# Rescheduling the mLSTM head pipeline across engines, and deeper lags with a longer probability ring in the neighbourhood attention

A Trainium2 kernel in raw Bass, reviewed for correctness before it was run.

## The reference

~~~python
import jax, jax.numpy as jnp
from jax import lax
import numpy as np
D_MODEL = 1024
BATCH = 1
SEQ = 1024
DEPTH = 1
DEC_BATCH = 1
DEC_SEQ = 1024
PAST_LEN = 128
GRID_W = 64
MIX_WIDTH = D_MODEL
MLSTM_WIDTH = MIX_WIDTH // 2
MLSTM_HEADS = 4
MLSTM_HEAD_DIM = MLSTM_WIDTH // MLSTM_HEADS
MLSTM_CHUNK = 128
NA_WIDTH = MIX_WIDTH - MLSTM_WIDTH
NA_HEAD_DIM = 64
NA_HEADS = NA_WIDTH // NA_HEAD_DIM
NA_MAX_KH = 8
NA_KW = 16
N_GATE_COLS = 2 * 2 * MLSTM_HEADS
IN_SPLITS = (MLSTM_WIDTH, MLSTM_WIDTH, MLSTM_WIDTH, MLSTM_WIDTH, N_GATE_COLS, NA_WIDTH, NA_WIDTH, NA_WIDTH)
IN_COLS = sum(IN_SPLITS)
IN_SPLIT_POINTS = tuple(int(s) for s in np.cumsum(IN_SPLITS)[:-1])
N_EXPERTS = 16
EC_CAPACITY_FACTOR = 2
D_EXPERT = D_MODEL
N_MOD = 6
RMS_EPS = 1e-6
kernel_name = "hymba_mlstm_natten_ec_encoder"
def rmsnorm(x, g):
    xf = x.astype(jnp.float32)
    y = xf * lax.rsqrt(jnp.mean(xf * xf, axis=-1, keepdims=True) + RMS_EPS)
    return (y * g.astype(jnp.float32)).astype(x.dtype)
def mlstm_chunkwise(q, k, v, log_i, log_f):
    B, H, T, d = q.shape
    L = MLSTM_CHUNK
    nc = T // L
    q = q.astype(jnp.float32).reshape(B, H, nc, L, d)
    k = (k.astype(jnp.float32) * (d ** -0.5)).reshape(B, H, nc, L, d)
    v = v.astype(jnp.float32).reshape(B, H, nc, L, d)
    li = log_i.astype(jnp.float32).reshape(B, H, nc, L)
    lf = log_f.astype(jnp.float32).reshape(B, H, nc, L)
    b = jnp.cumsum(lf, axis=-1)
    g = b[..., -1]
    a = g[..., None] - b + li
    m_loc = jnp.max(a, axis=-1)
    w = jnp.exp(a - m_loc[..., None])
    C_loc = jnp.einsum('bhcs,bhcsv,bhcsk->bhcvk', w, v, k)
    n_loc = jnp.einsum('bhcs,bhcsk->bhck', w, k)
    def step(carry, inp):
        C, n, m = carry
        g_c, m_l, C_l, n_l = inp
        m_new = jnp.maximum(g_c + m, m_l)
        s_old = jnp.exp(g_c + m - m_new)
        s_loc = jnp.exp(m_l - m_new)
        C_new = s_old[..., None, None] * C + s_loc[..., None, None] * C_l
        n_new = s_old[..., None] * n + s_loc[..., None] * n_l
        return (C_new, n_new, m_new), (C, n, m)
    init = (jnp.zeros((B, H, d, d), jnp.float32), jnp.zeros((B, H, d), jnp.float32), jnp.zeros((B, H), jnp.float32))
    xs = (jnp.moveaxis(g, 2, 0), jnp.moveaxis(m_loc, 2, 0), jnp.moveaxis(C_loc, 2, 0), jnp.moveaxis(n_loc, 2, 0))
    _, (C_s, n_s, m_s) = lax.scan(step, init, xs)
    C_s = jnp.moveaxis(C_s, 0, 2)
    n_s = jnp.moveaxis(n_s, 0, 2)
    m_s = jnp.moveaxis(m_s, 0, 2)
    tril = np.tril(np.ones((L, L), dtype=bool))
    Dlog = jnp.where(tril, b[..., :, None] - b[..., None, :] + li[..., None, :], -jnp.inf)
    inter = b + m_s[..., None]
    m_out = jnp.maximum(jnp.max(Dlog, axis=-1), inter)
    S = jnp.einsum('bhcjd,bhcsd->bhcjs', q, k) * jnp.exp(Dlog - m_out[..., None])
    s_int = jnp.exp(inter - m_out)
    num = jnp.einsum('bhcjs,bhcsv->bhcjv', S, v) + s_int[..., None] * jnp.einsum('bhcvk,bhcjk->bhcjv', C_s, q)
    den = jnp.sum(S, axis=-1) + s_int * jnp.einsum('bhck,bhcjk->bhcj', n_s, q)
    h = num / jnp.maximum(jnp.abs(den), jnp.exp(-m_out))[..., None]
    return h.reshape(B, H, T, d)
def neighbourhood_attention(q, k, v, rel_bias):
    B, T, H, d = q.shape
    rows = T // GRID_W
    kh = min(NA_MAX_KH, rows)
    qg = q.reshape(B, rows, GRID_W, H, d)
    kg = k.reshape(B, rows, GRID_W, H, d)
    vg = v.reshape(B, rows, GRID_W, H, d)
    cols = np.arange(GRID_W)
    col_start = np.clip(cols - NA_KW // 2, 0, GRID_W - NA_KW)
    col_idx = col_start[:, None] + np.arange(NA_KW)[None, :]
    dc_idx = col_idx - cols[:, None] + (NA_KW - 1)
    bias_c = rel_bias[:, :, dc_idx]
    scale = d ** -0.5
    def row_fn(r):
        r0 = jnp.clip(r - kh // 2, 0, rows - kh)
        k_rows = lax.dynamic_slice_in_dim(kg, r0, kh, axis=1)
        v_rows = lax.dynamic_slice_in_dim(vg, r0, kh, axis=1)
        k_win = k_rows[:, :, col_idx]
        v_win = v_rows[:, :, col_idx]
        q_r = lax.dynamic_index_in_dim(qg, r, axis=1, keepdims=False)
        s = jnp.einsum('bchd,bicjhd->bhcij', q_r, k_win).astype(jnp.float32) * scale
        dr_idx = r0 + jnp.arange(kh) - r + (NA_MAX_KH - 1)
        bias = jnp.take(bias_c, dr_idx, axis=1).transpose(0, 2, 1, 3)
        s = s + bias[None].astype(jnp.float32)
        p = jax.nn.softmax(s.reshape(B, H, GRID_W, kh * NA_KW), axis=-1).reshape(B, H, GRID_W, kh, NA_KW)
        return jnp.einsum('bhcij,bicjhd->bchd', p.astype(v.dtype), v_win)
    out = lax.map(row_fn, jnp.arange(rows))
    return out.transpose(1, 0, 2, 3, 4).reshape(B, T, H * d)
def token_mixer(h, w_in, b_gates, g_mlstm, na_rel_bias, w_out):
    B, T, _ = h.shape
    proj = h @ w_in
    q_m, k_m, v_m, o_m, gates, q_n, k_n, v_n = jnp.split(proj, IN_SPLIT_POINTS, axis=-1)
    to_heads = lambda t: t.reshape(B, T, MLSTM_HEADS, MLSTM_HEAD_DIM).transpose(0, 2, 1, 3)
    q_m, k_m, v_m = to_heads(q_m), to_heads(k_m), to_heads(v_m)
    gt = gates.astype(jnp.float32).reshape(B, T, 2, 2, MLSTM_HEADS) + b_gates.astype(jnp.float32)
    gt = jnp.transpose(gt, (2, 3, 0, 4, 1))
    h_fwd = mlstm_chunkwise(q_m, k_m, v_m, gt[0, 0], jax.nn.log_sigmoid(gt[0, 1]))
    flip = lambda t: jnp.flip(t, axis=2)
    h_bwd = flip(mlstm_chunkwise(flip(q_m), flip(k_m), flip(v_m), jnp.flip(gt[1, 0], axis=-1),
                                 jnp.flip(jax.nn.log_sigmoid(gt[1, 1]), axis=-1)))
    hm = (h_fwd + h_bwd).transpose(0, 2, 1, 3)
    hm = hm * lax.rsqrt(jnp.mean(hm * hm, axis=-1, keepdims=True) + RMS_EPS) * g_mlstm.astype(jnp.float32)
    hm = (hm.reshape(B, T, MLSTM_WIDTH) * jax.nn.sigmoid(o_m.astype(jnp.float32))).astype(h.dtype)
    to_na = lambda t: t.reshape(B, T, NA_HEADS, NA_HEAD_DIM)
    hn = neighbourhood_attention(to_na(q_n), to_na(k_n), to_na(v_n), na_rel_bias)
    return jnp.concatenate([hm, hn.astype(h.dtype)], axis=-1) @ w_out
def expert_choice_moe(h, w_router, w_gate, w_up, w_down):
    B, T, D = h.shape
    n = B * T
    xf = h.reshape(n, D)
    aff = jax.nn.softmax((xf @ w_router).astype(jnp.float32), axis=-1)
    cap = EC_CAPACITY_FACTOR * n // N_EXPERTS
    gate, idx = lax.top_k(aff.T, cap)
    xe = xf[idx]
    hid = jax.nn.silu(jnp.einsum('ecd,edf->ecf', xe, w_gate)) * jnp.einsum('ecd,edf->ecf', xe, w_up)
    ye = jnp.einsum('ecf,efd->ecd', hid, w_down) * gate[..., None].astype(h.dtype)
    y = jnp.zeros_like(xf).at[idx.reshape(-1)].add(ye.reshape(-1, D))
    return y.reshape(B, T, D)
def encoder_layer(x, c, w_ada, b_ada, g_pre_mix, g_post_mix, w_in, b_gates, g_mlstm, na_rel_bias, w_out,
                  g_pre_ffn, g_post_ffn, w_router, w_expert_gate, w_expert_up, w_expert_down):
    B = x.shape[0]
    mod = (jax.nn.silu(c) @ w_ada + b_ada).reshape(B, N_MOD, D_MODEL)[:, :, None, :]
    shift1, scale1, gate1, shift2, scale2, gate2 = [mod[:, i] for i in range(N_MOD)]
    h = rmsnorm(x, g_pre_mix) * (1 + scale1) + shift1
    x = x + gate1 * rmsnorm(token_mixer(h, w_in, b_gates, g_mlstm, na_rel_bias, w_out), g_post_mix)
    h = rmsnorm(x, g_pre_ffn) * (1 + scale2) + shift2
    x = x + gate2 * rmsnorm(expert_choice_moe(h, w_router, w_expert_gate, w_expert_up, w_expert_down), g_post_ffn)
    return x
def trunk(x, c, w_ada, b_ada, g_pre_mix, g_post_mix, w_in, b_gates, g_mlstm, na_rel_bias, w_out,
          g_pre_ffn, g_post_ffn, w_router, w_expert_gate, w_expert_up, w_expert_down):
    for l in range(DEPTH):
        x = encoder_layer(x, c, w_ada[l], b_ada[l], g_pre_mix[l], g_post_mix[l], w_in[l], b_gates[l], g_mlstm[l],
                          na_rel_bias[l], w_out[l], g_pre_ffn[l], g_post_ffn[l], w_router[l],
                          w_expert_gate[l], w_expert_up[l], w_expert_down[l])
    return x
def setup_inputs(seed: int = 0) -> dict:
    key = jax.random.key(seed)
    ks = jax.random.split(key, 24)
    nrm = lambda k, shape, s: jax.random.normal(k, shape, jnp.float32) * s
    gain = lambda k, shape: 1.0 + 0.05 * jax.random.normal(k, shape, jnp.float32)
    b_i = nrm(ks[10], (DEPTH, 2, MLSTM_HEADS), 0.1)
    b_f = jnp.linspace(3.0, 6.0, MLSTM_HEADS) + nrm(ks[11], (DEPTH, 2, MLSTM_HEADS), 0.1)
    return {
        'x_prompt': nrm(ks[0], (BATCH, SEQ, D_MODEL), 1.0),
        'x_sample': nrm(ks[1], (DEC_BATCH, DEC_SEQ, D_MODEL), 1.0),
        'c_prompt': nrm(ks[2], (BATCH, D_MODEL), 1.0),
        'c_sample': nrm(ks[3], (DEC_BATCH, D_MODEL), 1.0),
        'w_ada': nrm(ks[4], (DEPTH, D_MODEL, N_MOD * D_MODEL), 0.5 * D_MODEL ** -0.5),
        'b_ada': nrm(ks[5], (DEPTH, N_MOD * D_MODEL), 0.01),
        'g_pre_mix': gain(ks[6], (DEPTH, D_MODEL)),
        'g_post_mix': gain(ks[7], (DEPTH, D_MODEL)),
        'w_in': nrm(ks[8], (DEPTH, D_MODEL, IN_COLS), D_MODEL ** -0.5),
        'b_gates': jnp.stack([b_i, b_f], axis=2),
        'g_mlstm': gain(ks[12], (DEPTH, MLSTM_HEADS, MLSTM_HEAD_DIM)),
        'na_rel_bias': nrm(ks[13], (DEPTH, NA_HEADS, 2 * NA_MAX_KH - 1, 2 * NA_KW - 1), 0.1),
        'w_out': nrm(ks[14], (DEPTH, MIX_WIDTH, D_MODEL), MIX_WIDTH ** -0.5),
        'g_pre_ffn': gain(ks[15], (DEPTH, D_MODEL)),
        'g_post_ffn': gain(ks[16], (DEPTH, D_MODEL)),
        'w_router': nrm(ks[17], (DEPTH, D_MODEL, N_EXPERTS), D_MODEL ** -0.5),
        'w_expert_gate': nrm(ks[18], (DEPTH, N_EXPERTS, D_MODEL, D_EXPERT), D_MODEL ** -0.5),
        'w_expert_up': nrm(ks[19], (DEPTH, N_EXPERTS, D_MODEL, D_EXPERT), D_MODEL ** -0.5),
        'w_expert_down': nrm(ks[20], (DEPTH, N_EXPERTS, D_EXPERT, D_MODEL), D_EXPERT ** -0.5),
    }
def reference(x_prompt, x_sample, c_prompt, c_sample, w_ada, b_ada, g_pre_mix, g_post_mix, w_in, b_gates,
              g_mlstm, na_rel_bias, w_out, g_pre_ffn, g_post_ffn, w_router, w_expert_gate, w_expert_up,
              w_expert_down):
    y_prompt = trunk(x_prompt, c_prompt, w_ada, b_ada, g_pre_mix, g_post_mix, w_in, b_gates, g_mlstm, na_rel_bias,
                     w_out, g_pre_ffn, g_post_ffn, w_router, w_expert_gate, w_expert_up, w_expert_down)
    y_sample = trunk(x_sample, c_sample, w_ada, b_ada, g_pre_mix, g_post_mix, w_in, b_gates, g_mlstm, na_rel_bias,
                     w_out, g_pre_ffn, g_post_ffn, w_router, w_expert_gate, w_expert_up, w_expert_down)
    return (y_prompt, y_sample)
_drawn_inputs = setup_inputs
def setup_inputs(seed=0):
    import zlib
    import numpy as np
    out = dict(_drawn_inputs(seed))
    spreads = {}
    factors = {'g_post_ffn': 4.048}
    for name, (base, spread) in spreads.items():
        noise = np.random.default_rng([zlib.crc32(name.encode()), seed]).standard_normal(out[name].shape)
        drawn = base * np.exp(spread * noise) if base else spread * noise
        out[name] = __import__('jax').numpy.asarray(drawn.astype(out[name].dtype))
    for name, factor in factors.items():
        out[name] = (out[name] * factor).astype(out[name].dtype)
    return out
~~~

## The kernel before

This version passed the check below.

Parts that the change does not touch are left out, as marked.

~~~python
import numpy as np
import concourse.bass as bass
from concourse import mybir
from contextlib import ExitStack
F32 = mybir.dt.float32
F32R = mybir.dt.float32r
U32 = mybir.dt.uint32
ALU = mybir.AluOpType
ACT = mybir.ActivationFunctionType
AX = mybir.AxisListType
P = 128
GROUPS = 2
SEQ = 1024
D = 1024
KC = D // P
TT = SEQ // P
HALF = 512
BANKS = 8
EPS = 1e-6
N_MOD = 6
M_HEADS = 4
M_DIM = 128
MW = M_HEADS * M_DIM
A_HEADS = 8
A_DIM = 64
GRID_W = 64
N_EXPERTS = 16
CAP = 2 * SEQ // N_EXPERTS
GATES = 4 * M_HEADS
NEG = -1e30
ONE = 1
SHIFT1, SCALE1, GATE1, SHIFT2, SCALE2, GATE2 = range(N_MOD)
class Space:
# ... lines 34 to 57 left out
    def sb(self, name, shape, dt=F32):
        return self.ctx.enter_context(self.nc.sbuf_tensor(f"{self.stage}_{name}", shape, dt))
    def ps(self, name, shape, dt=F32):
        return self.ctx.enter_context(self.nc.psum_tensor(f"{self.stage}_{name}", shape, dt))
    def soft_sem(self, name):
        self.soft.append(self.nc.alloc_semaphore(f"{self.stage}_{name}"))
        return self.soft[-1]
    def sem(self, name):
        self.used.append(self.nc.alloc_semaphore(f"{self.stage}_{name}"))
# ... lines 67 to 74 left out
def front(nc, io):
    with ExitStack() as ctx:
        x = ctx.enter_context(nc.sbuf_tensor("x_tokens", [P, TT, D], F32))
        adaln(nc, io, x)
        projections(nc, io, x)
def adaln(nc, io, x):
    NB = N_MOD * D // HALF
    RING = 4
    ROUNDS = NB // RING
# ... lines 84 to 169 left out
def projections(nc, io, x):
    UNITS = 8
    FM = 4
    TM = 3
    BLK = HALF // P * 2
    PER_G = (FM + TM) * BLK + 2
    STAGES = 4
    HB = KC * 2
# ... lines 178 to 182 left out
    with ExitStack() as ctx:
# ... lines 184 to 230 left out
        def _(sp):
            sp.dma_start(g_pre[:, :], io["g_pre_mix"]).then_inc(g_loaded, 16)
            def load(g, u, su):
                for h, (c0, cw) in enumerate(w_cols(su)):
                    sp.wait_ge(w_lo_ready, ONE + ((g * UNITS + u) * 2 - 1 + h if su or h else (g * UNITS + u) * 2))
                    src = io["w_gates"][:, :, c0:c0 + cw] if su == UNITS - 1 else io["w_units"][u, :, :, c0:c0 + cw]
                    sp.dma_start(wf[:, h, :, 0:cw], src).then_inc(w_loaded[h], 16)
# ... lines 238 to 269 left out
        def _(act):
            def split_hi(g, u, su):
                for h, (c0, cw) in enumerate(w_cols(su)):
                    act.wait_ge(w_loaded[h], ONE + (g * UNITS + u) * 16 + 16)
                    if h == 0:
                        if su or g:
                            act.wait_ge(blk_done, ONE + (g * PER_G + (u - 1) * BLK if su else g * PER_G - 2))
                    nc.scalar.activation(w_hi[:, slot_of(su), :, c0:c0 + cw], wf[:, h, :, 0:cw], ACT.Copy).then_inc(w_hi_ready, 1)
            def slot_of(su):
                return su % 2
            def evac(g, slot, bank, m, k, rows):
                act.wait_ge(blk_done, ONE + g * PER_G + m + 1)
                act.wait_ge(stored[slot], ONE + 16 * (g * uses(slot) + k))
                nc.scalar.activation(stage[0:rows, slot, :], acc[0:rows, bank, :], ACT.Copy).then_inc(evac_done, 1)
            def squares(g):
                act.wait_ge(x_loaded, ONE + 16 * g)
# ... lines 286 to 321 left out
        def _(dve):
# ... lines 323 to 341 left out
            for g in range(GROUPS):
# ... lines 343 to 345 left out
                for b in range(HB):
# ... lines 347 to 349 left out
                    dve.drain()
                    nc.vector.tensor_tensor(h_lo[:, k, c:c + HALF], hf[:, b % 2, :], h_hi[:, k, c:c + HALF].bitcast(F32), ALU.subtract).then_inc(h_ready, 1)
                with dve.Fori(0, FM // 2) as up:
                    for j in range(2):
# ... lines 354 to 413 left out
def mlstm(nc, io):
    NH = GROUPS * M_HEADS
    C = SEQ // P
    R = 32 + NH
    BWD = 32
    V1 = M_DIM + 2
    QU, QW, QI, QE = range(4)
    K_SCALE = float(M_DIM) ** -0.5
    STEPS = C
# ... lines 423 to 425 left out
    with ExitStack() as ctx:
# ... lines 427 to 438 left out
        G = s.part([R, C])
# ... lines 440 to 451 left out
        E = s.part([P, 2, 2, SEQ])
# ... lines 453 to 519 left out
        def _(sp):
# ... lines 521 to 527 left out
            sp.dma_start(bias[:, :], io["b_gates"]).then_inc(g_loaded, 16)
            sp.dma_start(g_cols[:, :], io["g_mlstm"]).then_inc(g_loaded, 16)
            sp.wait_ge(rows_ready, ONE + 2)
            sp.dma_start(io["nmx"], t1[:, :]).then_inc(rows_stored, 16)
            sp.dma_start(io["sold"], so[:, :]).then_inc(rows_stored, 16)
            sp.wait_ge(rows_stored, ONE + 32)
            def load(n, j, first=False):
                if not first:
                    sp.wait_ge(nd_ready, ONE + (n - 1) * STEPS)
                sp.dma_start(qT[:, j, :], qk[0, n]).then_inc(qk_loaded[j], 16)
                sp.dma_start(kT[:, j, :], qk[1, n]).then_inc(qk_loaded[j], 16)
                for d in range(2):
                    sp.dma_start(E[:, j, d, :], io["nmx"][bass.ds(n + d * BWD, 1), :].to_broadcast([P, SEQ])).then_inc(e_loaded[j], 16)
                    sp.dma_start(sold[:, j, d, :], io["sold"][bass.ds(n + d * BWD, 1), :].to_broadcast([P, C])).then_inc(e_loaded[j], 16)
                sp.dma_start(v1[:, j, :, 0:M_DIM], vov[0, n]).then_inc(v_loaded[j], 16)
            def load_o(n, j, first=False):
                if not first:
                    sp.wait_ge(hn_ready, ONE + n - 1)
                sp.dma_start(og[:, j, :, :], vov[1, n]).then_inc(o_loaded[j], 16)
            def store(n, j):
                sp.wait_ge(out_ready, ONE + 2 * n + 2)
                sp.dma_start(mix[0, n], outT[:, j, :]).then_inc(out_stored[j], 16)
            for j in range(2):
# ... lines 551 to 569 left out
        def _(pool):
# ... lines 571 to 595 left out
            def head_kw(n, j):
                pool.wait_ge(kt_ready, ONE + 2 * n + 2)
                pool.wait_ge(arg_ready, ONE + n + 1)
                if not (isinstance(n, int) and n < 2):
                    pool.wait_ge(nd_ready, ONE + (n - 1) * STEPS)
                for d in range(2):
                    a = nc.gpsimd.tensor_tensor(kw[:, j, d, :, :], kt[:, :].rearrange("p (c t) -> p c t", t=P),
# ... lines 603 to 625 left out
        def _(act):
# ... lines 627 to 635 left out
            for q, bank in enumerate((pC, pC, pA, pA)):
                act.wait_ge(cols_turned, ONE + q + 1)
                nc.scalar.activation(cols[:, q, :, 0:R], bank[:, q % 2, 0:C * R].rearrange("p (c r) -> p c r", r=R), ACT.Copy,
                                     scale=K_SCALE if q == QW else 1.0).then_inc(cols_ready, 1)
            def head_exp(n, j):
                act.wait_ge(arg_ready, ONE + n + 1)
                nc.scalar.activation(E[:, j, :, :], E[:, j, :, :], ACT.Exp).then_inc(exp_ready, 1)
            def head_kt(n, half):
                act.wait_ge(k_turned, ONE + 2 * n + half + 1)
                if half == 0 and not (isinstance(n, int) and n == 0):
                    act.wait_ge(kw_ready, ONE + n)
                nc.scalar.activation(kt[:, half * HALF:(half + 1) * HALF], pKS[:, 0, :], ACT.Copy).then_inc(kt_ready, 1)
            def head_step(n, j, i):
                act.wait_ge(b_done, ONE + n * (STEPS - 1) + i)
                act.wait_ge(nd_ready, ONE + n * STEPS + i - 1)
                for d, c in ((0, i), (1, C - 1 - i)):
                    a = nc.scalar.activation(inter[:, i % 2, d, :], pB[:, i % 2, d * V1:(d + 1) * V1], ACT.Copy,
                                             scale=col[:, j, QI, c, d:d + 1])
                a.then_inc(inter_ready, 1)
            def head_gate(n, j):
                act.wait_ge(o_loaded[j], ONE + (n - j) * 8 + 16)
                nc.scalar.activation(og[:, j, :, :], og[:, j, :, :], ACT.Sigmoid).then_inc(og_ready, 1)
            def head_square(n):
                act.wait_ge(hf_ready, ONE + n + 1)
                nc.scalar.activation(hb[:, :, :], hf[:, :, :], ACT.Square).then_inc(sq_ready, 1)
            def head_out(n, j, half):
                if half == 0:
                    act.wait_ge(out_stored[j], ONE + (n - j) * 8)
                act.wait_ge(o_turned, ONE + 2 * n + half + 1)
                nc.scalar.activation(outT[:, j, half * HALF:(half + 1) * HALF], pKS[:, 1, :], ACT.Copy, scale=gcol[:, 0:1]).then_inc(out_ready, 1)
            head_exp(0, 0)
            for half in range(2):
                head_kt(0, half)
            def body(n, j, first, last):
                for i in range(1, STEPS):
                    head_step(n, j, i)
                    if i == 1:
                        if not last:
                            head_kt(n + 1, 0)
                        if not first:
                            head_gate(n - 1, 1 - j)
                    if i == 3:
                        if not last:
                            head_kt(n + 1, 1)
                        if not first:
                            head_square(n - 1)
                    if i == 4 and not last:
                        head_exp(n + 1, 1 - j)
                if not first:
                    for half in range(2):
                        head_out(n - 1, 1 - j, half)
            over_heads(act, body)
            head_gate(NH - 1, 1)
            head_square(NH - 1)
            for half in range(2):
                head_out(NH - 1, 1, half)
        @block.vector
        def _(dve):
            dve.wait_ge(pool_ready, ONE + 1)
            dve.wait_ge(g_loaded, ONE + 16 * 10)
            nc.vector.tensor_scalar(li[:, :], li[:, :], bias[:, 0:1], None, ALU.add)
            nc.vector.tensor_scalar(fr[:, :], fr[:, :], bias[:, 1:2], None, ALU.add)
            nc.vector.tensor_scalar(drop[:, :], keep[:, :], -1.0, -NEG, ALU.add, ALU.mult)
# ... lines 699 to 756 left out
            def head_state(n, j, i):
                if i:
                    dve.drain()
                    dve.wait_ge(c_done, ONE + n * (STEPS - 1) + i)
                    dve.wait_ge(b_done, ONE + n * (STEPS - 1) + max(i - 2, 0))
                    for d, c in ((0, i - 1), (1, C - i)):
                        new, old = cst[:, i % 2, d, :], cst[:, (i - 1) % 2, d, :]
# ... lines 764 to 769 left out
            def head_sum(n, j, i):
                dve.wait_ge(a_done, ONE + n * STEPS + i + 1)
                both = nd[:, j, i:2 * C - i:2 * C - 1 - 2 * i, :]
                pa = pA[:, i % 2, 0:2 * V1].rearrange("p (d v) -> p d v", v=V1)
                if i:
                    dve.wait_ge(inter_ready, ONE + n * (STEPS - 1) + i)
                    nc.vector.tensor_tensor(both, pa, inter[:, i % 2, :, :], ALU.add).then_inc(nd_ready, 1)
                else:
                    nc.vector.tensor_copy(both, pa).then_inc(nd_ready, 1)
            def finish_head(n, j, piece):
# ... lines 780 to 782 left out
                    dve.drain()
                    emo = col[:, j, QE, :, :].rearrange("p c d -> p d c")
                    r1v = r1[:, :].rearrange("p (d c) -> p d c", d=2)
                    nc.vector.tensor_tensor(r1v, r1v, emo, ALU.max)
                    dve.drain()
                    nc.vector.reciprocal(rr[:, :], r1[:, :]).then_inc(rr_ready, 1)
                elif piece == 1:
                    nc.vector.tensor_tensor(hf[:, :, :], nd[:, j, 0:C, 0:M_DIM], rr[:, 0:C].unsqueeze(2).to_broadcast([P, C, M_DIM]), ALU.mult)
                elif piece == 2:
                    dve.wait_ge(hb_ready, ONE + n + 1)
                    nc.vector.tensor_tensor(hf[:, :, :], hf[:, :, :], hb[:, :, :], ALU.add).then_inc(hf_ready, 1)
                elif piece == 3:
                    dve.wait_ge(sq_ready, ONE + n + 1)
                    nc.vector.tensor_reduce(ss[:, :], hb[:, :, :], AX.X, ALU.add)
                    dve.drain()
                    nc.vector.tensor_scalar(ss[:, :], ss[:, :], 1.0 / M_DIM, EPS, ALU.mult, ALU.add).then_inc(mean_ready, 1)
                elif piece == 4:
                    dve.wait_ge(og_ready, ONE + n + 1)
                    nc.vector.tensor_tensor(og[:, j, :, :], hf[:, :, :], og[:, j, :, :], ALU.mult)
                    dve.wait_ge(out_ready, ONE + 2 * n)
                    nc.vector.tensor_copy(gcol[:, 0:1], g_cols[:, bass.ds(n, 1)])
                else:
                    dve.wait_ge(o_turned, ONE + 2 * n)
                    dve.wait_ge(r2_ready, ONE + n + 1)
                    nc.vector.tensor_tensor(hn[:, j, :, :], og[:, j, :, :], r2[:, :].unsqueeze(2).to_broadcast([P, C, M_DIM]), ALU.mult).then_inc(hn_ready, 1)
            dve.wait_ge(cols_ready, ONE + 4)
            head_args(0, 0)
            head_sf(0, 0)
            PIECE_AFTER = {0: 0, 1: 1, 3: 2, 4: 3, 5: 4, 6: 5}
            def body(n, j, first, last):
                for i in range(STEPS):
                    head_state(n, j, i)
                    if i:
                        head_sum(n, j, i - 1)
                    if not first and i in PIECE_AFTER:
                        dve.drain()
                        finish_head(n - 1, 1 - j, PIECE_AFTER[i])
                    if i == 2 and not last:
                        head_args(n + 1, 1 - j)
                head_sum(n, j, STEPS - 1)
                if not last:
                    head_sf(n + 1, 1 - j)
            over_heads(dve, body)
            for piece in range(6):
                dve.drain()
                finish_head(NH - 1, 1, piece)
        @block.tensor
        def _(pe):
            pe.wait_ge(pool_ready, ONE + 1)
            pe.wait_ge(dve_step, ONE + 2)
            pe.wait_ge(rows_ready, ONE + 2)
            for q, (rows, bank) in enumerate(zip((li, quant[0], quant[1], quant[2]), (pC, pC, pA, pA))):
                for c in range(C):
                    mm = nc.tensor.transpose(bank[:, q % 2, c * R:(c + 1) * R], rows[:, c * P:(c + 1) * P], ident[0:R, 0:R])
                mm.then_inc(cols_turned, 1)
            def head_k(n, j, half):
                pe.wait_ge(qk_loaded[j], ONE + (n - j) * 16 + 32)
                if half:
# ... lines 841 to 845 left out
            def head_s(n, j, half):
                if half:
                    pe.wait_ge(out_ready, ONE + (max(2 * n - 2, 0) if isinstance(n, int) else 2 * n - 2))
                else:
                    pe.wait_ge(kt_ready, ONE + 2 * n + 2)
# ... lines 851 to 855 left out
            def head_step(n, j, i):
                chunks = ((0, i), (1, C - 1 - i))
                pe.wait_ge(nd_ready, ONE + (n * STEPS + i - 1 if i else n * STEPS))
                for d, c in chunks:
                    mm = nc.tensor.matmul(pA[:, i % 2, d * V1:(d + 1) * V1], E[:, j, d, c * P:(c + 1) * P], v1[:, j, c, :], start=True, stop=True)
                mm.then_inc(a_done, 1)
                if i < STEPS - 1:
                    pe.wait_ge(cst_ready, ONE + (n * (STEPS - 1) + i - 1 if i else n * (STEPS - 1)))
                    for d, c in chunks:
                        mm = nc.tensor.matmul(pC[:, (i + 1) % 2, d * V1:(d + 1) * V1], kw[:, j, d, c, :], v1[:, j, c, :], start=True, stop=True)
                    mm.then_inc(c_done, 1)
                if i:
                    if i >= 3:
                        pe.wait_ge(inter_ready, ONE + n * (STEPS - 1) + i - 2)
                    pe.wait_ge(cst_ready, ONE + n * (STEPS - 1) + i)
                    for d, c in chunks:
                        mm = nc.tensor.matmul(pB[:, i % 2, d * V1:(d + 1) * V1], qT[:, j, c * P:(c + 1) * P], cst[:, i % 2, d, :], start=True, stop=True)
                    mm.then_inc(b_done, 1)
            def head_o(n, j, half):
                pe.wait_ge(hn_ready, ONE + n + 1)
                if half:
                    pe.wait_ge(out_ready, ONE + 2 * n + 1)
                for c in range(C // 2):
                    k = half * (C // 2) + c
                    mm = nc.tensor.transpose(pKS[:, 1, c * P:(c + 1) * P], hn[:, j, k, :], ident[:, :])
                mm.then_inc(o_turned, 1)
            for half in range(2):
                head_k(0, 0, half)
            for half in range(2):
                head_s(0, 0, half)
            def body(n, j, first, last):
                pe.wait_ge(v_loaded[j], ONE + (n - j) * 8 + 16)
                pe.wait_ge(sf_ready, ONE + 2 * n + 2)
                pe.wait_ge(kw_ready, ONE + n + 1)
                for i in range(STEPS):
                    head_step(n, j, i)
                    if i in (0, 2) and not last:
                        head_k(n + 1, 1 - j, i // 2)
                    if i == STEPS - 2 and not last:
                        head_s(n + 1, 1 - j, 0)
                if not first:
                    for half in range(2):
                        head_o(n - 1, 1 - j, half)
                if not last:
                    head_s(n + 1, 1 - j, 1)
            over_heads(pe, body)
            for half in range(2):
                head_o(NH - 1, 1, half)
ROWS = SEQ // GRID_W
KH, KW = 8, 16
QR, QC = 4, 32
KC_COLS = 40
RB = ROWS // QR
CH = GRID_W // QC
COL0 = [0, GRID_W - KC_COLS]
START = [0, 0, 4, 8]
NROWS = [8, 11, 11, 8]
CHUNK = 3 * KC_COLS
NCH = [3, 4, 4, 3]
WIN = [n * KC_COLS for n in NROWS]
WIN_AT = [sum(WIN[:i]) for i in range(RB)]
CH_AT = [sum(NCH[:i]) for i in range(RB)]
WIN_ALL = sum(WIN)
CH_ALL = sum(NCH)
def attention(nc, io):
    PAIRS = GROUPS * A_HEADS // 2
    U = RB * CH * 2
    RS, RP, RT, RO = 4, 8, 2, 2
    TURN, GIVE = 3, 4
    Q_SCALE = float(A_DIM) ** -0.5
    qk = io["qk_t"].rearrange("u (n p) t -> u n p t", p=P)
    v_view = io["vov"].rearrange("u n (r c) d -> u n r c d", c=GRID_W)
    mix = io["mix_t"]
    units = [(ch, rb, hh) for ch in range(CH) for rb in range(RB) for hh in range(2)]
    with ExitStack() as ctx:
        s = Space(nc, ctx, "na")
        ident = s.sb("ident", [P, P])
        qf = s.sb("qf", [P, SEQ])
        kf = s.sb("kf", [P, SEQ])
        q_hi = s.sb("q_hi", [P, 2, SEQ], F32R)
        q_lo = s.sb("q_lo", [P, 2, SEQ], F32R)
        k_hi = s.sb("k_hi", [P, 2, SEQ], F32R)
        k_lo = s.sb("k_lo", [P, 2, SEQ], F32R)
        bias = s.sb("bias", [P, 2, 2, CH, WIN_ALL])
        v = s.sb("v", [P, 2, CH, CH_ALL, P])
        sc = s.sb("sc", [P, RS, max(WIN)])
        pr = s.sb("pr", [P, RP, max(WIN)])
        pt = s.sb("pt", [P, RT, HALF])
        nmax = s.sb("nmax", [P, U])
        sums = s.sb("sums", [P, U])
        gate = s.sb("gate", [P, U])
        rsum = s.sb("rsum", [P, U])
        outT = s.sb("outT", [P, 2, ROWS, GRID_W])
        pS = s.ps("pS", [P, RS, HALF])
        pT = s.ps("pT", [P, RT, HALF])
        pO = s.ps("pO", [P, RO, HALF])
        ready = s.sem("ready")
        q_loaded = s.sem("q_loaded")
        k_loaded = s.sem("k_loaded")
        b_loaded = s.sems("b_loaded", 2)
# ... lines 956 to 969 left out
        V_DMAS = CH * CH_ALL
        def over_pairs(eng, body):
# ... lines 972 to 975 left out
            body(PAIRS - 1, 1, False, True)
        def lagged(m, j, i, lag, first):
            if i >= lag:
                return m, j, i - lag
            return None if first else (m - 1, 1 - j, U + i - lag)
        @block.sync
        def _(sp):
            def load(m, hp, j, k):
# ... lines 984 to 986 left out
                if k is not None:
                    sp.wait_ge(pv_done, ONE + (m - 1) * U)
                sp.dma_start(bias[:, j, :, :, :], io["na_bias"][hp]).then_inc(b_loaded[j], 16)
                if k is None:
# ... lines 991 to 1003 left out
            def store(m, j):
                sp.wait_ge(out_ready, ONE + (m + 1) * (U // 2))
                sp.dma_start(mix[1, m].rearrange("p (r c) -> p r c", c=GRID_W), outT[:, j, :, :]).then_inc(out_stored[j], 16)
            for hp in range(2):
# ... lines 1008 to 1015 left out
            for j in range(2):
                sp.wait_ge(out_stored[j], ONE + 16 * PAIRS // 2)
        @block.gpsimd
        def _(pool):
# ... lines 1020 to 1024 left out
        def _(act):
            def split_q(m, j):
                act.wait_ge(q_loaded, ONE + 16 * m + 16)
                nc.scalar.activation(q_hi[:, j, :].rearrange("p (h r c) -> p h r c", h=CH, c=QC),
                                     qf[:, :].rearrange("p (r h c) -> p h r c", h=CH, c=QC), ACT.Copy, scale=Q_SCALE).then_inc(hi_ready, 1)
            def split_k(m, j):
                act.wait_ge(k_loaded, ONE + 16 * m + 16)
                nc.scalar.activation(k_hi[:, j, :], kf[:, :], ACT.Copy).then_inc(hi_ready, 1)
            def body(m, j, first, last):
                for i in range(U):
                    ch, rb, hh = units[i]
                    n = WIN[rb]
                    act.wait_ge(sc_ready, ONE + m * U + i + 1)
                    if not (first and i < RP):
                        act.wait_ge(p_turned, ONE + m * U + i - RP + 1)
                    nc.scalar.activation(pr[:, i % RP, 0:n], sc[:, i % RS, 0:n], ACT.Exp, scale=-1.0, bias=nmax[:, i:i + 1],
                                         accum_out=sums[:, i:i + 1]).then_inc(exp_ready, 1)
                    turn_out(lagged(m, j, i, TURN, first))
                    give_out(lagged(m, j, i, GIVE, first))
                    if not last and i == 4:
                        split_q(m + 1, 1 - j)
                    if not last and i == 8:
                        split_k(m + 1, 1 - j)
            def turn_out(at):
                if at is None:
                    return
                m, j, i = at
                w = NCH[units[i][1]] * P
                act.wait_ge(p_turned, ONE + m * U + i + 1)
                act.wait_ge(pv_done, ONE + (m * U + i - RT + 1 if not isinstance(m, int) or m * U + i >= RT else 0))
                nc.scalar.activation(pt[0:CHUNK, i % RT, 0:w], pT[0:CHUNK, i % RT, 0:w], ACT.Copy).then_inc(pt_ready, 1)
            def give_out(at):
                if at is None or units[at[2]][2] == 0:
                    return
                m, j, i = at
                ch, rb, _ = units[i]
                act.wait_ge(pv_done, ONE + m * U + i + 1)
                if i == 1 and not isinstance(m, int) or isinstance(m, int) and m >= 2 and i == 1:
                    act.wait_ge(out_stored[j], ONE + (m - j) * 8)
                nc.scalar.activation(outT[:, j, rb * QR:(rb + 1) * QR, ch * QC:(ch + 1) * QC],
                                     pO[:, (i // 2) % RO, 0:P].rearrange("p (r c) -> p r c", c=QC), ACT.Copy).then_inc(out_ready, 1)
            split_q(0, 0)
            split_k(0, 0)
            over_pairs(act, body)
            for i in range(U, U + GIVE):
                if i - TURN < U:
                    turn_out((PAIRS - 1, 1, i - TURN))
                give_out((PAIRS - 1, 1, i - GIVE))
        @block.vector
        def _(dve):
            def split(m, j, which):
                dve.wait_ge(hi_ready, ONE + 2 * m + 1 + which)
                if which:
                    nc.vector.tensor_tensor(k_lo[:, j, :], kf[:, :], k_hi[:, j, :].bitcast(F32), ALU.subtract).then_inc(lo_ready, 1)
                    return
                for ch in range(CH):
                    tiles = lambda t: t[:, j, ch * HALF:(ch + 1) * HALF].rearrange("p (r c) -> p r c", c=QC)
                    a = nc.vector.scalar_tensor_tensor(tiles(q_lo), qf[:, :].rearrange("p (r h c) -> p h r c", h=CH, c=QC)[:, ch], Q_SCALE,
                                                       tiles(q_hi).bitcast(F32), ALU.mult, ALU.subtract)
                a.then_inc(lo_ready, 1)
            def body(m, j, first, last):
                dve.wait_ge(b_loaded[j], ONE + (m - j) * 8 + 16)
                for i in range(U):
# ... lines 1088 to 1090 left out
                    if not (first and i < RS):
                        dve.wait_ge(exp_ready, ONE + m * U + i - RS + 1)
                    nc.vector.memset(gate[:, i:i + 1], 0.0)
                    nc.vector.tensor_tensor_reduce(out=sc[:, i % RS, 0:n], in0=pS[:, i % RS, 0:n],
# ... lines 1095 to 1101 left out
            def normalise(at):
# ... lines 1103 to 1108 left out
                dve.drain()
                nc.vector.tensor_scalar(pr[:, i % RP, 0:n], pr[:, i % RP, 0:n], rsum[:, i:i + 1], None, ALU.mult).then_inc(pr_ready, 1)
            for which in range(2):
                split(0, 0, which)
# ... lines 1113 to 1115 left out
        def _(pe):
            grid = lambda t, j, hh: t[hh * A_DIM:(hh + 1) * A_DIM, j, :].rearrange("p (r c) -> p r c", c=GRID_W)
            def body(m, j, first, last):
                for i in range(U):
                    ch, rb, hh = units[i]
                    n = WIN[rb]
                    pe.wait_ge(lo_ready, ONE + 2 * m + 2)
                    if not (first and i < RS):
                        pe.wait_ge(sc_ready, ONE + m * U + i - RS + 1)
                    out = pS[:, i % RS, 0:n]
                    for t, (q, k) in enumerate(((q_hi, k_hi), (q_hi, k_lo), (q_lo, k_hi))):
                        tile = (ch * RB + rb) * P
                        mm = nc.tensor.matmul(out, q[hh * A_DIM:(hh + 1) * A_DIM, j, tile:tile + P],
                                              grid(k, j, hh)[:, START[rb]:START[rb] + NROWS[rb], COL0[ch]:COL0[ch] + KC_COLS],
                                              start=(t == 0), stop=(t == 2))
                    mm.then_inc(qk_done, 1)
                    turn(lagged(m, j, i, TURN, first))
                    product(lagged(m, j, i, GIVE, first))
            def turn(at):
                if at is None:
                    return
                m, j, i = at
                rb = units[i][1]
                pe.wait_ge(pr_ready, ONE + m * U + i + 1)
                if not (isinstance(m, int) and m == 0 and i < RT):
                    pe.wait_ge(pt_ready, ONE + m * U + i - RT + 1)
                for c in range(NCH[rb]):
                    k0 = WIN[rb] - CHUNK if c == NCH[rb] - 1 else c * CHUNK
                    mm = nc.tensor.transpose(pT[0:CHUNK, i % RT, c * P:(c + 1) * P], pr[:, i % RP, k0:k0 + CHUNK], ident[:, :])
                mm.then_inc(p_turned, 1)
            def product(at):
                if at is None:
                    return
                m, j, i = at
                ch, rb, hh = units[i]
                pe.wait_ge(pt_ready, ONE + m * U + i + 1)
                if i == 0:
                    pe.wait_ge(v_loaded[j], ONE + (m - j) * 8 * V_DMAS + 16 * V_DMAS)
                if hh == 0 and not (isinstance(m, int) and m == 0 and i // 2 < RO):
                    pe.wait_ge(out_ready, ONE + m * (U // 2) + i // 2 - RO + 1)
                for c in range(NCH[rb]):
                    mm = nc.tensor.matmul(pO[hh * A_DIM:(hh + 1) * A_DIM, (i // 2) % RO, 0:P],
                                          v[0:CHUNK, j, ch, CH_AT[rb] + c, hh * A_DIM:(hh + 1) * A_DIM],
                                          pt[0:CHUNK, i % RT, c * P:(c + 1) * P], start=(c == 0), stop=(c == NCH[rb] - 1))
                mm.then_inc(pv_done, 1)
            pe.wait_ge(ready, ONE + 1)
            over_pairs(pe, body)
            for i in range(U, U + GIVE):
                if i - TURN < U:
                    turn((PAIRS - 1, 1, i - TURN))
                product((PAIRS - 1, 1, i - GIVE))
def output(nc, io):
    TOK = 2 * P
    NB = SEQ // TOK
    BLOCKS = GROUPS * NB
    x_view = io["x"].rearrange("(t p) n -> t p n", p=P)
    x1_view = io["x1"].rearrange("(t p) n -> t p n", p=P)
    h2_view = io["h2"].rearrange("(t p) n -> t p n", p=P)
    aff_view = io["aff"].rearrange("g e (t p) -> g t e p", p=P)
    mix = io["mix_t"].rearrange("s (g c) p t -> g s p c t", g=GROUPS)
    mod_row = io["mod"].rearrange("g (m n) -> g m n", n=D)
    w_view = io["w_out"].rearrange("(k p) n -> p k n", p=P)
    with ExitStack() as ctx:
# ... lines 1179 to 1318 left out
        def _(act):
            def split_m(b, j):
                act.wait_ge(m_loaded[j], (b - j) * 16 + 32)
                if b >= 2:
                    act.wait_ge(y_done, (b - 1) * 4)
                nc.scalar.activation(m_hi[:, j, :, :], mf[:, j, :, :], ACT.Copy).then_inc(m_hi_ready, 1)
            split_m(0, 0)
            for k in range(KC):
                act.wait_ge(w_loaded[k % 2], (k // 2) * 16 + 16)
                nc.scalar.activation(w_hi[:, k, :], wf[:, k % 2, :], ACT.Copy).then_inc(w_hi_ready, 1)
            def body(b, jb, jr, first, last):
                if not last:
# ... lines 1331 to 1342 left out
            def after(t, j):
                if t < 0:
                    return
                for h in range(2):
                    act.wait_ge(h_turned, 2 * t + h + 1)
                    if t:
                        act.wait_ge(l_done, t)
                    nc.scalar.activation(h2T[:, h * 4:h * 4 + 4, :], pt[:, h, :].rearrange("p (k t) -> p k t", t=P), ACT.Copy).then_inc(hT_ready, 1)
                turn_back(t - 3, 1 - j)
            def turn_back(t, j):
# ... lines 1353 to 1355 left out
                if t >= 2:
                    act.wait_ge(a_stored[j], (t // 2) * 16)
                nc.scalar.activation(affT[:, j, :], pa[:, 0:P], ACT.Copy).then_inc(aT_ready, 1)
            over_blocks(act, body)
            last = GROUPS * TT - 1
# ... lines 1361 to 1490 left out
def experts(nc, io):
    NE = N_EXPERTS
    R = GROUPS * NE
    ROUNDS = CAP // 8
    PIECE = 2
    NP = KC // PIECE
    GATE, UP, DOWN = range(3)
    ZEROS = GROUPS * TT
    BK = 4
    mats = [io[f"w_expert_{n}"].rearrange("e (q a p) n -> e q p a n", p=P, a=PIECE) for n in ("gate", "up", "down")]
    with ExitStack() as ctx:
# ... lines 1502 to 1548 left out
        block = ctx.enter_context(nc.Block())
        def piece(e, step, q):
            if step == GATE:
                at = 0 if isinstance(e, int) and e == 0 else 3 * e - 1
# ... lines 1553 to 1566 left out
        def _(sp):
            sp.dma_start(aff[:, :], io["aff"].rearrange("g e t -> (g e) t")).then_inc(a_loaded, 16)
            def load(e, step, first=False):
                for q in range(NP):
                    if not first:
                        sp.wait_ge(w_lo_ready, ONE + piece(e, step, q) - NP + 1)
                    sp.dma_start(wf[:, q, :, :], mats[step][e, q]).then_inc(w_loaded[q], 16)
            load(0, GATE, True)
# ... lines 1575 to 1581 left out
        def _(pool):
# ... lines 1583 to 1592 left out
            def gather(e, j, first=False):
# ... lines 1594 to 1597 left out
                for g in range(GROUPS):
                    pool.indirect_dma_start(xe[:, g, :], None, io["h2"], bass.IndirectOffsetOnAxis(ap=idx_in[:, j, g:g + 1], axis=0)).then_inc(gathered, 16)
            def scatter(e, j):
                nc.gpsimd.tensor_copy(gcol[:, j, :], by_expert(gate_c, e)).then_inc(gcol_ready, 1)
                for g in range(GROUPS):
                    pool.wait_ge(ye_ready, ONE + e * GROUPS + g + 1)
# ... lines 1604 to 1617 left out
        def _(act):
            def split(e, step, qs=range(NP), first=False):
                for q in qs:
                    n = piece(e, step, q)
                    act.wait_ge(w_loaded[q], ONE + piece(e, step, 0) * (16 // NP) + 16)
                    if not first:
                        act.wait_ge(piece_done, ONE + n - NP + 1)
                    nc.scalar.activation(w_hi[:, q, :, :], wf[:, q, :, :], ACT.Copy).then_inc(w_hi_ready, 1)
            def turned_out(e, dst, turned, done):
                for b in range(BK):
                    act.wait_ge(turned, ONE + e * BK + b + 1)
                    bank = acc[:, dst[1], b, :].rearrange("p (k t) -> p k t", t=P)
                    nc.scalar.activation(dst[0][:, b // 2, b % 2 * 4:b % 2 * 4 + 4, :], bank, ACT.Copy).then_inc(done, 1)
            def silu(e, j, first=False):
                act.wait_ge(piece_done, ONE + piece(e, GATE, NP))
                if not first:
                    act.wait_ge(h_turned, ONE + e * BK)
                for b in range(BK):
                    nc.scalar.activation(hid[:, b // 2, b % 2 * HALF:(b % 2 + 1) * HALF], acc[:, j, b, :], ACT.Silu).then_inc(silu_ready, 1)
            def weigh(e, j):
                act.wait_ge(piece_done, ONE + piece(e, DOWN, NP))
                act.wait_ge(gcol_ready, ONE + e + 1)
                act.wait_ge(added, (ZEROS + e * GROUPS) * 16)
# ... lines 1641 to 1665 left out
        def _(dve):
# ... lines 1667 to 1684 left out
            def split(e, step, qs=range(NP)):
                for q in qs:
                    dve.wait_ge(w_hi_ready, ONE + piece(e, step, q) + 1)
                    nc.vector.tensor_tensor(w_lo[:, q, :, :], wf[:, q, :, :], w_hi[:, q, :, :].bitcast(F32), ALU.subtract).then_inc(w_lo_ready, 1)
            def turned_out(e, hi, lo, j, hi_ready, done):
# ... lines 1690 to 1767 left out
def finish(nc, io):
    SLOTS = 4
    tiles = lambda t: t.rearrange("(i j p) n -> i j p n", j=SLOTS, p=P)
    y_view, x1_view, out_view = tiles(io["y"]), tiles(io["x1"]), tiles(io["out"])
    N = GROUPS * TT // SLOTS
# ... lines 1773 to 1854 left out
def layer(nc, io):
    for name, shape in (("mod", [GROUPS, N_MOD * D]), ("qk_t", [4, D, SEQ]), ("vov", [3, KC, SEQ, P]),
# ... lines 1857 to 1859 left out
        io[name] = nc.dram_tensor(f"scratch_{name}", shape, F32, kind="Internal").ap()
# ... lines 1861 to 1887 left out
def kernel(**inputs):
# ... lines 1889 to 1897 left out
    arrays = {
# ... lines 1899 to 1906 left out
        "g_mlstm": np.tile(a["g_mlstm"][0].T, (1, GROUPS)),
# ... lines 1908 to 1919 left out
    io = {name[3:]: nc.dram_tensor(name, value.shape, mybir.dt.from_np(value.dtype), kind="ExternalInput").ap()
          for name, value in arrays.items()}
    io["out"] = nc.dram_tensor("out", [GROUPS * SEQ, D], F32, kind="ExternalOutput").ap()
# ... lines 1923 to 1926 left out
~~~

## The change

The change spreads per-head side work in `mlstm` more evenly over the eight steps. The key transposes and arguments of the next head move earlier. The normalisation pieces of the previous head are reordered, and its output transposes move into steps 6 and 7 instead of trailing the loop. In `attention` the transposed-probability ring grows from two to four slots. Copy, product and output get their own lags (4, 6, 7), so PE and ACT wait on each other less.

~~~diff
--- before.py
+++ after.py
@@ -666,25 +666,22 @@
             head_exp(0, 0)
             for half in range(2):
                 head_kt(0, half)
             def body(n, j, first, last):
+                if not last:
+                    head_kt(n + 1, 0)
                 for i in range(1, STEPS):
                     head_step(n, j, i)
-                    if i == 1:
-                        if not last:
-                            head_kt(n + 1, 0)
-                        if not first:
-                            head_gate(n - 1, 1 - j)
-                    if i == 3:
-                        if not last:
-                            head_kt(n + 1, 1)
-                        if not first:
-                            head_square(n - 1)
+                    if i == 1 and not first:
+                        head_gate(n - 1, 1 - j)
+                    if i == 2 and not last:
+                        head_kt(n + 1, 1)
+                    if i == 3 and not first:
+                        head_square(n - 1)
                     if i == 4 and not last:
                         head_exp(n + 1, 1 - j)
-                if not first:
-                    for half in range(2):
-                        head_out(n - 1, 1 - j, half)
+                    if i >= STEPS - 2 and not first:
+                        head_out(n - 1, 1 - j, i - (STEPS - 2))
             over_heads(act, body)
             head_gate(NH - 1, 1)
             head_square(NH - 1)
             for half in range(2):
@@ -791,34 +788,35 @@
                 elif piece == 2:
                     dve.wait_ge(hb_ready, ONE + n + 1)
                     nc.vector.tensor_tensor(hf[:, :, :], hf[:, :, :], hb[:, :, :], ALU.add).then_inc(hf_ready, 1)
                 elif piece == 3:
+                    dve.wait_ge(og_ready, ONE + n + 1)
+                    nc.vector.tensor_tensor(og[:, j, :, :], hf[:, :, :], og[:, j, :, :], ALU.mult)
+                    dve.wait_ge(out_ready, ONE + 2 * n)
+                    nc.vector.tensor_copy(gcol[:, 0:1], g_cols[:, bass.ds(n, 1)])
+                elif piece == 4:
                     dve.wait_ge(sq_ready, ONE + n + 1)
                     nc.vector.tensor_reduce(ss[:, :], hb[:, :, :], AX.X, ALU.add)
                     dve.drain()
                     nc.vector.tensor_scalar(ss[:, :], ss[:, :], 1.0 / M_DIM, EPS, ALU.mult, ALU.add).then_inc(mean_ready, 1)
-                elif piece == 4:
-                    dve.wait_ge(og_ready, ONE + n + 1)
-                    nc.vector.tensor_tensor(og[:, j, :, :], hf[:, :, :], og[:, j, :, :], ALU.mult)
-                    dve.wait_ge(out_ready, ONE + 2 * n)
-                    nc.vector.tensor_copy(gcol[:, 0:1], g_cols[:, bass.ds(n, 1)])
                 else:
                     dve.wait_ge(o_turned, ONE + 2 * n)
                     dve.wait_ge(r2_ready, ONE + n + 1)
                     nc.vector.tensor_tensor(hn[:, j, :, :], og[:, j, :, :], r2[:, :].unsqueeze(2).to_broadcast([P, C, M_DIM]), ALU.mult).then_inc(hn_ready, 1)
             dve.wait_ge(cols_ready, ONE + 4)
             head_args(0, 0)
             head_sf(0, 0)
-            PIECE_AFTER = {0: 0, 1: 1, 3: 2, 4: 3, 5: 4, 6: 5}
+            PIECES_AFTER = {0: (0,), 2: (1,), 3: (2,), 4: (3, 4), 5: (5,)}
             def body(n, j, first, last):
                 for i in range(STEPS):
                     head_state(n, j, i)
                     if i:
                         head_sum(n, j, i - 1)
-                    if not first and i in PIECE_AFTER:
+                    if not first and i in PIECES_AFTER:
                         dve.drain()
-                        finish_head(n - 1, 1 - j, PIECE_AFTER[i])
-                    if i == 2 and not last:
+                        for piece in PIECES_AFTER[i]:
+                            finish_head(n - 1, 1 - j, piece)
+                    if i == 1 and not last:
                         head_args(n + 1, 1 - j)
                 head_sum(n, j, STEPS - 1)
                 if not last:
                     head_sf(n + 1, 1 - j)
@@ -888,15 +886,14 @@
                 pe.wait_ge(sf_ready, ONE + 2 * n + 2)
                 pe.wait_ge(kw_ready, ONE + n + 1)
                 for i in range(STEPS):
                     head_step(n, j, i)
-                    if i in (0, 2) and not last:
-                        head_k(n + 1, 1 - j, i // 2)
-                    if i == STEPS - 2 and not last:
+                    if i < 2 and not last:
+                        head_k(n + 1, 1 - j, i)
+                    if i == STEPS - 3 and not last:
                         head_s(n + 1, 1 - j, 0)
-                if not first:
-                    for half in range(2):
-                        head_o(n - 1, 1 - j, half)
+                    if i >= STEPS - 2 and not first:
+                        head_o(n - 1, 1 - j, i - (STEPS - 2))
                 if not last:
                     head_s(n + 1, 1 - j, 1)
             over_heads(pe, body)
             for half in range(2):
@@ -919,10 +916,10 @@
 CH_ALL = sum(NCH)
 def attention(nc, io):
     PAIRS = GROUPS * A_HEADS // 2
     U = RB * CH * 2
-    RS, RP, RT, RO = 4, 8, 2, 2
-    TURN, GIVE = 3, 4
+    RS, RP, RT, RC, RO = 4, 8, 2, 4, 2
+    TURN, COPY, PROD, GIVE = 3, 4, 6, 7
     Q_SCALE = float(A_DIM) ** -0.5
     qk = io["qk_t"].rearrange("u (n p) t -> u n p t", p=P)
     v_view = io["vov"].rearrange("u n (r c) d -> u n r c d", c=GRID_W)
     mix = io["mix_t"]
@@ -939,9 +936,9 @@
         bias = s.sb("bias", [P, 2, 2, CH, WIN_ALL])
         v = s.sb("v", [P, 2, CH, CH_ALL, P])
         sc = s.sb("sc", [P, RS, max(WIN)])
         pr = s.sb("pr", [P, RP, max(WIN)])
-        pt = s.sb("pt", [P, RT, HALF])
+        pt = s.sb("pt", [P, RC, HALF])
         nmax = s.sb("nmax", [P, U])
         sums = s.sb("sums", [P, U])
         gate = s.sb("gate", [P, U])
         rsum = s.sb("rsum", [P, U])
@@ -1033,14 +1030,14 @@
             def body(m, j, first, last):
                 for i in range(U):
                     ch, rb, hh = units[i]
                     n = WIN[rb]
+                    turn_out(lagged(m, j, i, COPY, first))
                     act.wait_ge(sc_ready, ONE + m * U + i + 1)
                     if not (first and i < RP):
                         act.wait_ge(p_turned, ONE + m * U + i - RP + 1)
                     nc.scalar.activation(pr[:, i % RP, 0:n], sc[:, i % RS, 0:n], ACT.Exp, scale=-1.0, bias=nmax[:, i:i + 1],
                                          accum_out=sums[:, i:i + 1]).then_inc(exp_ready, 1)
-                    turn_out(lagged(m, j, i, TURN, first))
                     give_out(lagged(m, j, i, GIVE, first))
                     if not last and i == 4:
                         split_q(m + 1, 1 - j)
                     if not last and i == 8:
@@ -1050,10 +1047,10 @@
                     return
                 m, j, i = at
                 w = NCH[units[i][1]] * P
                 act.wait_ge(p_turned, ONE + m * U + i + 1)
-                act.wait_ge(pv_done, ONE + (m * U + i - RT + 1 if not isinstance(m, int) or m * U + i >= RT else 0))
-                nc.scalar.activation(pt[0:CHUNK, i % RT, 0:w], pT[0:CHUNK, i % RT, 0:w], ACT.Copy).then_inc(pt_ready, 1)
+                act.wait_ge(pv_done, ONE + (m * U + i - RC + 1 if not isinstance(m, int) or m * U + i >= RC else 0))
+                nc.scalar.activation(pt[0:CHUNK, i % RC, 0:w], pT[0:CHUNK, i % RT, 0:w], ACT.Copy).then_inc(pt_ready, 1)
             def give_out(at):
                 if at is None or units[at[2]][2] == 0:
                     return
                 m, j, i = at
@@ -1066,10 +1063,10 @@
             split_q(0, 0)
             split_k(0, 0)
             over_pairs(act, body)
             for i in range(U, U + GIVE):
-                if i - TURN < U:
-                    turn_out((PAIRS - 1, 1, i - TURN))
+                if i - COPY < U:
+                    turn_out((PAIRS - 1, 1, i - COPY))
                 give_out((PAIRS - 1, 1, i - GIVE))
         @block.vector
         def _(dve):
             def split(m, j, which):
@@ -1129,9 +1126,9 @@
                                               grid(k, j, hh)[:, START[rb]:START[rb] + NROWS[rb], COL0[ch]:COL0[ch] + KC_COLS],
                                               start=(t == 0), stop=(t == 2))
                     mm.then_inc(qk_done, 1)
                     turn(lagged(m, j, i, TURN, first))
-                    product(lagged(m, j, i, GIVE, first))
+                    product(lagged(m, j, i, PROD, first))
             def turn(at):
                 if at is None:
                     return
                 m, j, i = at
@@ -1155,16 +1152,16 @@
                     pe.wait_ge(out_ready, ONE + m * (U // 2) + i // 2 - RO + 1)
                 for c in range(NCH[rb]):
                     mm = nc.tensor.matmul(pO[hh * A_DIM:(hh + 1) * A_DIM, (i // 2) % RO, 0:P],
                                           v[0:CHUNK, j, ch, CH_AT[rb] + c, hh * A_DIM:(hh + 1) * A_DIM],
-                                          pt[0:CHUNK, i % RT, c * P:(c + 1) * P], start=(c == 0), stop=(c == NCH[rb] - 1))
+                                          pt[0:CHUNK, i % RC, c * P:(c + 1) * P], start=(c == 0), stop=(c == NCH[rb] - 1))
                 mm.then_inc(pv_done, 1)
             pe.wait_ge(ready, ONE + 1)
             over_pairs(pe, body)
-            for i in range(U, U + GIVE):
+            for i in range(U, U + PROD):
                 if i - TURN < U:
                     turn((PAIRS - 1, 1, i - TURN))
-                product((PAIRS - 1, 1, i - GIVE))
+                product((PAIRS - 1, 1, i - PROD))
 def output(nc, io):
     TOK = 2 * P
     NB = SEQ // TOK
     BLOCKS = GROUPS * NB
~~~

## The check

The check is the build for the chip, then a run in the instruction-level simulator with its race detector on. The run must end, and the outputs must be finite and agree with the reference within bounds. The ways it can end:

A. it passes
B. a data race: two accesses to the same memory (SBUF, PSUM or DRAM) that nothing orders, a PSUM bank conflict among them
C. a semaphore race: a wait that different increments can meet, or an increment or clear that is not ordered with a wait and can change what the wait sees
D. deadlock or hang: instructions wait on each other for ever, whether the build finds the cycle, the simulator stops, or the run times out
E. NaN or inf turns up in an output or on the way
F. wrong values: finite, but they differ from the reference by more than the check allows
G. a read of memory that was never written or still holds another tile's data, or an access out of bounds
H. the build refuses the kernel: no space, an operand or instruction that the hardware rules do not allow, or a check of the builder such as low-precision accumulation
I. the chip stops the program with an error

## The review, before the run

**Attention, `pt` ring.** ACT writes slot `i % RC` after `pv_done ≥ m*U + i - RC + 1`, so product i-4 has finished. PE reads the slot after `pt_ready ≥ m*U + i + 1`. Writer, reader and wait all use RC = 4, and U = 16 is a multiple of 4, so slots agree across pairs. `pT` keeps two banks, and `turn` still waits for copy i-2.

**Attention, cycles.** At PE trip i, `turn(i-3)` needs copy i-5, which opens ACT trip i-1. That copy needs transpose i-5 (PE trip i-2) and product i-9 (PE trip i-3). `product(i-6)` needs copy i-6 (ACT trip i-2). For even units it also needs give i-9, again ACT trip i-2, whose product ran at PE trip i-3. Every edge points backwards.

**Attention, epilogue.** The bodies end at turn 12, product 9, copy 11 and give 8. The PE tail (trips 16–21) runs turns 13–15 and products 10–15. The ACT tail (trips 16–22) runs copies 12–15 and gives 9–15. Nothing is lost or doubled, and the tail's waits resolve in order.

**Attention, PSUM.** `pO` is rewritten only after `out_ready` for the pair two earlier. The Trainium skill's PSUM page says collisions are judged per bank and 32-partition quadrant; no bank here is read and written without a wait between.

**Attention, space.** `pt` adds 4 KiB per partition. The stage totals about 157 KB, under the roughly 208 KiB the skill's SBUF page gives.

**Attention, sync queue (least trusted).** The last give of pair m-1 moves from ACT trip 3 to trip 6 of body m, past `split_q(m + 1, ...)` at trip 4. If the sync queue ran `store(m-1)` before loading `qf` for m+1, ACT and SP would wait on each other for ever. The loop that fixes this order is not shown. `load` has its own `sp.wait_ge(pv_done, ONE + (m - 1) * U)`, which would be redundant after that store, so loads very likely come first. Even if `qf` were loaded after that `pv_done` wait, product 15 runs at PE trip 5. It needs only copy 15 (ACT trip 3), and the preceding turn needs copy 0, at the start of ACT trip 4 and before the split.

**mLSTM, `pKS`.** PE order is still `head_s` half 0, two `head_o`, then `head_s` half 1. `head_o(n-1, 0)` overwrites scores of head n already consumed, because the body opens with `sf_ready ≥ 2n+2`. Half 1 waits `out_ready ≥ 2(n-1)+1`. The closing `head_s` waits for `2n`.

**mLSTM, key copies.** `head_kt(n+1, 0)` now opens the ACT body. It needs `head_k` after PE step 0 and `kw_ready ≥ n+1`, which PE itself awaits. `head_kt(n+1, 1)` follows ACT step 2, while its transpose follows PE step 1.

**mLSTM, output in steps 6 and 7.** PE at step 6 waits `hn_ready ≥ n`, from DVE trip 5. That trip needs only PE steps up to 4 and ACT steps up to 4. `head_out` half 0 follows ACT step 6 and releases `head_o` half 1 at PE step 7.

**mLSTM, pieces.** Old pieces 3 and 4 are swapped in number and in position.
- The `og` product at trip 4 needs the sigmoid from ACT trip 1 and `hf` from trip 3, with drains between.
- The reduction waits `sq_ready`, and the square waits `hf_ready` from trip 3.
- `gcol` waits for the previous head's outputs and is set before `hn_ready`.
- Pieces 3 and 4 share no written data, so no drain is needed between them.
- The tail's gate-then-square order suits the new numbering.

**mLSTM, `head_args` at trip 1.** It may overwrite `col[:, 1-j]`, whose last reader, piece 0, ran at trip 0; `head_state` drains in between. Its load waits only for head n-1's sums. Trip 1 has no piece, just as trip 2 had none before.

**Numerics.** Arithmetic and reduction order are unchanged. `pt` is read only over columns written for the same unit.

Chances: A 80%, B 4%, C 2%, D 9%, E 1%, F 2%, G 1%, H 1%, I 0%.

Forecast: A

## The result

The version passed the check.

## Which parts matter

Each of these was run through the same check:

- the change without its part at lines 670 to 795 (from `for i in range(1, STEPS):`) of the kernel before: failed with a data race ("RaceCondition: Single-core race (core 0) / READ(ml_parts) without proper synchronization with prior op WRITE(ml_parts) that updates ml_o_loaded0 to 33, but this READ only waited on ml_o_loaded0 >= 17 since its last clear or decrement (266 increments before that are not counted). The prior op is SDMA packets on HWDGE queue of SP (qSPDynamicHW) engines 0,1,2,3,4,5,6,7,8,9,10,11,12,13,14,15 (#200 on engine 0). / Prior Instruction I-3517 :  SP DMACopy out=[dt.float32@ml_parts_set+18914:[[43008, 128], [128, 8], [1, 128]], R64[SP_bcreg0_lo:SP_bcreg0_hi]] in=[d")
- the change without its part at lines 1054 to 1071 (from `act.wait_ge(pv_done, ONE + (m * U + i - RT + 1 if not isinstance(m, in`) of the kernel before: read memory that it had not written, or went out of bounds ("RuntimeError: Attempt to read data for sbuf tensor na_pt (id: 43) accessed memory that's potentially conflicting with /   - ml_parts (line 59, ")
- the change without its part at lines 1133 to 1166 (from `product(lagged(m, j, i, GIVE, first))`) of the kernel before: gave wrong values ("output 0 (1, 1024, 1024): relative error 1.965e-01 (under 2e-2 is asked for); farthest at (0, 338, 739): 14.9325532913208 for 1.5924205780029297 / output 1 (1, 1024, 1024): relative error 1.761e-01 (under 2e-2 is asked for); farthest at (0, 892, 15): -8.637167930603027 for 1.7557005882263184")

## Why

**The `pt` ring (settled by two runs).** Three lines must agree. ACT's guard is `ONE + (m * U + i - RC + 1 ...)`, ACT writes `pt[0:CHUNK, i % RC, 0:w]`, and PE reads `pt[0:CHUNK, i % RC, c * P:(c + 1) * P]`. The guard makes copy i wait for product i-4, the last reader of that slot. `pt_ready` makes product i wait for copy i. U = 16 is a multiple of 4, so slots match across pairs.

With ACT's guard, write and tail put back, copies fill only slots 0 and 1. Product 2 then reads slot 2, which nothing ever writes. The run reported an invalid read of `na_pt`.

With PE's part put back, PE reads slot `i % RT` at lag `GIVE`, now 7. Product 2 comes in PE trip 9, after `turn(6)`, whose wait on `pt_ready` is `ONE + 5`, so copy 4 is complete. Copy 4 sits in slot 0, so product 2 takes unit 4's probabilities. The next writer of slot 0, copy 8, waits for product 4. Everything counted here is ordered, which fits a run that reported no race but a relative error of about 0.2.

**The finishing pieces of a head (settled by one run, with an inference).** `load_o(n, j)` reuses an `og` slot after `sp.wait_ge(hn_ready, ONE + n - 1)`. That wait counts on `hn_ready` rising once per head, after the last read of `og`. In the new code each number 0 to 4 has its own branch. Only piece 5 reaches the `else` with `.then_inc(hn_ready, 1)`.

The run without lines 670 to 795 raced between a read and a load that brings `ml_o_loaded0` to 33. The destination's `[128, 8], [1, 128]` pattern fits `og[:, j, :, :]`; the `v1` slices have row step `V1` = 130. By `ONE + (n - j) * 8 + 16`, 17 is head 0's load and 33 is head 2's.

The line range suggests that this run put ACT's old `body` back and lost the inserted `og` branch and `elif piece == 4:`, while the old piece 4 stayed deleted. Piece 4 then falls into the `else`. The first `hn_ready` increment of head 0 satisfies head 2's load, and piece 5 reads the slot again. The numbers fit, but the trimmed source is not printed.

**Pieces 3 and 4 in one trip.** Piece 3 reads `hf` and `og` and writes `og` and `gcol`. Piece 4 reads `hb` and writes `ss`, with its own drain before `ss` is used. Piece 3's `hf` comes from trip 3, with drains between. A missing drain was not run.

**`head_o` and `head_out` in steps 6 and 7.** PE at step 6 waits for `hn_ready` from DVE trip 5, which needs PE and ACT only up to step 4. ACT's first `head_out` follows its step 6 and releases PE's second `head_o` at step 7. All these edges point backwards. Moving `head_o` to the end of step 3 would reverse one, because DVE trip 5 needs `c_done` from PE step 4. That was not run.

**Attention lags.** Copy i-4 opens ACT trip i and needs the transpose from PE trip i-1. Product i-6 needs the copy from ACT trip i-2. Each tail drains its own lag.

**Not settled.** The sync engine's order of loads and stores in `attention`, and most of the Pool code, are left out above. The pass covers them but does not explain them. No run isolates the new lags, the moved `head_kt` and `head_args`, or the `head_o` moves. Whether the new schedule is faster is not shown.

## On a chip

No run on a chip is shown. The simulator pass leaves open whether real timing exposes a PSUM overlap that its detector does not model; the Trainium skill's page on PSUM says that the hardware neither stalls nor arbitrates such a collision, but raises an error. As for the accumulation flags, every printed matmul group opens with `start=True` or `start=(t == 0)` / `start=(c == 0)`.

## The review in hindsight

The forecast was right. The step that decided it was "Writer, reader and wait all use RC = 4, and U = 16 is a multiple of 4, so slots agree across pairs", together with the edge-by-edge trace of the lags. Two of the three runs broke that agreement and failed.

One real gap remains. The review followed the renumbered pieces by their data and drains, but never counted `hn_ready` increments per head. It also never named `load_o`, whose wait on that semaphore guards reuse of the `og` slots. The first run failed on that reuse. The check was available: six piece numbers, one branch each, and one increment of `hn_ready`, in the `else`.

The place it trusted least, the sync queue in `attention`, rests on a sound inference from `load`'s own `pv_done` wait. The pass agrees with it, but no run tested it separately. Its largest share after A went to deadlock, while the three runs failed as a race, an unwritten read and wrong values.

## What to carry to other kernels

When a ring grows, check the reuse guard, the writer's index and the reader's index as one set. A mismatch on the writer's side was an unwritten read here, while one on the reader's side gave wrong numbers with no race reported. When numbered pieces are reordered under an `if`/`elif`/`else`, confirm that each number reaches its own branch and that each semaphore still rises as often per trip as its distant waiters count on, DMA loads included.
